# A change to a kernel

A Trainium2 kernel in Tile. Each change is traced through the code before it is run; then its result is given, and at the end why.

## The reference

~~~python
import jax, jax.numpy as jnp
from jax import lax
import numpy as np
D_MODEL = 2048
BATCH = 1
SEQ = 256
DEPTH = 2
GRID_W = 64
HEAD_DIM = 128
NA_HEADS = D_MODEL // HEAD_DIM
NA_WIN_ROWS = 8
NA_WIN_COLS = 16
DIL_GROUPS = ((128, 1), (512, 4), (2048, 16))
DIL_HEADS = 8
ROPE_THETA = 500000.0
ROPE_DIM = HEAD_DIM // 4
D_FF = 4 * D_MODEL
N_MIXERS = 2
BLOCK_Q = 128
EPS = 1e-6
NEG = -1e30
kernel_name = "hybrid_natten_dilated_encoder"
def rms_norm(x, g):
    xf = x.astype(jnp.float32)
    y = xf * lax.rsqrt(jnp.mean(xf * xf, axis=-1, keepdims=True) + EPS)
    return (y * g.astype(jnp.float32)).astype(x.dtype)
def sq_relu_mlp(h, w1, w2):
    return jnp.square(jax.nn.relu(h @ w1)) @ w2
def neighbourhood_attention(h, w_qkv, rpb, w_o):
    B, T, _ = h.shape
    rows = T // GRID_W
    kh = min(NA_WIN_ROWS, rows)
    kw = NA_WIN_COLS
    qkv = (h @ w_qkv).reshape(B, rows, GRID_W, 3, NA_HEADS, HEAD_DIM)
    q = qkv[:, :, :, 0] * (HEAD_DIM ** -0.5)
    k = qkv[:, :, :, 1]
    v = qkv[:, :, :, 2]
    cols = np.arange(GRID_W)
    col_start = np.clip(cols - kw // 2, 0, GRID_W - kw)
    col_mask = (cols[None, :] >= col_start[:, None]) & (cols[None, :] < col_start[:, None] + kw)
    col_idx = np.clip(cols[None, :] - cols[:, None] + NA_WIN_COLS - 1, 0, 2 * NA_WIN_COLS - 2)
    rpb_cols = rpb[:, :, col_idx].transpose(0, 2, 1, 3)
    mask = jnp.asarray(col_mask)[:, None, :]
    def one_row(r):
        rs = jnp.clip(r - kh // 2, 0, rows - kh)
        q_r = lax.dynamic_index_in_dim(q, r, axis=1, keepdims=False)
        k_r = lax.dynamic_slice_in_dim(k, rs, kh, axis=1)
        v_r = lax.dynamic_slice_in_dim(v, rs, kh, axis=1)
        row_off = rs + jnp.arange(kh) - r
        bias = jnp.take(rpb_cols, row_off + NA_WIN_ROWS - 1, axis=2)
        s = jnp.einsum('bqhd,brwhd->bhqrw', q_r, k_r).astype(jnp.float32)
        s = s + bias.astype(jnp.float32)[None]
        s = jnp.where(mask, s, NEG)
        p = jax.nn.softmax(s, axis=(-2, -1))
        return jnp.einsum('bhqrw,brwhd->bqhd', p.astype(v.dtype), v_r)
    out = lax.map(one_row, jnp.arange(rows))
    out = out.transpose(1, 0, 2, 3, 4).reshape(B, T, NA_HEADS * HEAD_DIM)
    return out @ w_o
def apply_partial_rotary(x, cos, sin):
    half = ROPE_DIM // 2
    x1 = x[..., :half]
    x2 = x[..., half:ROPE_DIM]
    return jnp.concatenate([x1 * cos - x2 * sin, x2 * cos + x1 * sin, x[..., ROPE_DIM:]], axis=-1)
def banded_attention(q, k, v, half):
    L, hd = q.shape[-2], q.shape[-1]
    lead = q.shape[:-2]
    nl = len(lead)
    qb = min(BLOCK_Q, L)
    nb = -(-L // qb)
    pad = nb * qb - L
    qp = jnp.pad(q, [(0, 0)] * nl + [(0, pad), (0, 0)]).reshape(*lead, nb, qb, hd)
    kp = jnp.pad(k, [(0, 0)] * nl + [(half, half + pad), (0, 0)])
    vp = jnp.pad(v, [(0, 0)] * nl + [(half, half + pad), (0, 0)])
    idx = np.arange(nb)[:, None] * qb + np.arange(qb + 2 * half)[None, :]
    kb = jnp.take(kp, idx, axis=-2)
    vb = jnp.take(vp, idx, axis=-2)
    qpos = np.arange(nb)[:, None] * qb + np.arange(qb)[None, :]
    kpos = idx - half
    valid = ((np.abs(kpos[:, None, :] - qpos[:, :, None]) <= half)
             & (kpos[:, None, :] >= 0) & (kpos[:, None, :] < L))
    s = jnp.einsum('...nqd,...nkd->...nqk', qp, kb).astype(jnp.float32)
    s = jnp.where(jnp.asarray(valid), s, NEG)
    lse = jax.nn.logsumexp(s, axis=-1)
    p = jnp.exp(s - lse[..., None])
    o = jnp.einsum('...nqk,...nkd->...nqd', p.astype(v.dtype), vb)
    o = o.reshape(*lead, nb * qb, hd)[..., :L, :]
    lse = lse.reshape(*lead, nb * qb)[..., :L]
    return o, lse
def dilated_attention(h, w_qkv, w_o):
    B, T, _ = h.shape
    G = len(DIL_GROUPS)
    qkv = (h @ w_qkv).reshape(B, T, G, 3, DIL_HEADS, HEAD_DIM)
    pos = jnp.arange(T, dtype=jnp.float32)
    inv_freq = ROPE_THETA ** (-jnp.arange(0, ROPE_DIM, 2, dtype=jnp.float32) / ROPE_DIM)
    ang = pos[:, None] * inv_freq[None, :]
    cos = jnp.cos(ang)[:, None, :].astype(h.dtype)
    sin = jnp.sin(ang)[:, None, :].astype(h.dtype)
    outs, lses = [], []
    for g, (window, dil) in enumerate(DIL_GROUPS):
        L = T // dil
        n_side = (window // 2) // dil
        def split(t):
            return t.reshape(B, L, dil, DIL_HEADS, HEAD_DIM).transpose(0, 3, 2, 1, 4)
        q = apply_partial_rotary(qkv[:, :, g, 0], cos, sin) * (HEAD_DIM ** -0.5)
        k = apply_partial_rotary(qkv[:, :, g, 1], cos, sin)
        v = qkv[:, :, g, 2]
        o, lse = banded_attention(split(q), split(k), split(v), n_side)
        outs.append(o.transpose(0, 3, 2, 1, 4).reshape(B, T, DIL_HEADS, HEAD_DIM))
        lses.append(lse.transpose(0, 3, 2, 1).reshape(B, T, DIL_HEADS))
    wts = jax.nn.softmax(jnp.stack(lses, axis=0), axis=0)
    o = jnp.einsum('gbth,gbthd->bthd', wts.astype(h.dtype), jnp.stack(outs, axis=0))
    return o.reshape(B, T, DIL_HEADS * HEAD_DIM) @ w_o
def setup_inputs(seed: int = 0) -> dict:
    key = jax.random.key(seed)
    ks = jax.random.split(key, 16)
    f32 = jnp.float32
    G = len(DIL_GROUPS)
    def w(k, shape, fan_in):
        return jax.random.normal(k, shape, f32) * (fan_in ** -0.5)
    def gain(k):
        return 1.0 + 0.02 * jax.random.normal(k, (D_MODEL,), f32)
    return {
        "x": jax.random.normal(ks[0], (BATCH, SEQ, D_MODEL), f32),
        "na_norm": gain(ks[1]),
        "na_wqkv": w(ks[2], (D_MODEL, 3 * NA_HEADS * HEAD_DIM), D_MODEL),
        "na_rpb": 0.1 * jax.random.normal(ks[3], (NA_HEADS, 2 * NA_WIN_ROWS - 1, 2 * NA_WIN_COLS - 1), f32),
        "na_wo": w(ks[4], (NA_HEADS * HEAD_DIM, D_MODEL), NA_HEADS * HEAD_DIM),
        "ffn0_norm": gain(ks[5]),
        "ffn0_w1": w(ks[6], (D_MODEL, D_FF), D_MODEL),
        "ffn0_w2": w(ks[7], (D_FF, D_MODEL), D_FF),
        "dil_norm": gain(ks[8]),
        "dil_wqkv": w(ks[9], (D_MODEL, G * 3 * DIL_HEADS * HEAD_DIM), D_MODEL),
        "dil_wo": w(ks[10], (DIL_HEADS * HEAD_DIM, D_MODEL), DIL_HEADS * HEAD_DIM),
        "ffn1_norm": gain(ks[11]),
        "ffn1_w1": w(ks[12], (D_MODEL, D_FF), D_MODEL),
        "ffn1_w2": w(ks[13], (D_FF, D_MODEL), D_FF),
        "final_norm": gain(ks[14]),
    }
def reference(x, na_norm, na_wqkv, na_rpb, na_wo, ffn0_norm, ffn0_w1, ffn0_w2,
              dil_norm, dil_wqkv, dil_wo, ffn1_norm, ffn1_w1, ffn1_w2, final_norm):
    mixer_norms = (na_norm, dil_norm)
    ffns = ((ffn0_norm, ffn0_w1, ffn0_w2), (ffn1_norm, ffn1_w1, ffn1_w2))
    for i in range(DEPTH):
        m = i % N_MIXERS
        hn = rms_norm(x, mixer_norms[m])
        if m == 0:
            x = x + neighbourhood_attention(hn, na_wqkv, na_rpb, na_wo)
        else:
            x = x + dilated_attention(hn, dil_wqkv, dil_wo)
        g, w1, w2 = ffns[i]
        x = x + sq_relu_mlp(rms_norm(x, g), w1, w2)
    return rms_norm(x, final_norm)
_drawn_inputs = setup_inputs
def setup_inputs(seed=0):
    import zlib
    import numpy as np
    out = dict(_drawn_inputs(seed))
    spreads = {}
    factors = {'na_norm': 7.214,
     'na_rpb': 2.717,
     'ffn0_norm': 2.935,
     'dil_norm': 8.0,
     'ffn1_norm': 12.824,
     'final_norm': 7.816}
    for name, (base, spread) in spreads.items():
        noise = np.random.default_rng([zlib.crc32(name.encode()), seed]).standard_normal(out[name].shape)
        drawn = base * np.exp(spread * noise) if base else spread * noise
        out[name] = __import__('jax').numpy.asarray(drawn.astype(out[name].dtype))
    for name, factor in factors.items():
        out[name] = (out[name] * factor).astype(out[name].dtype)
    return out
~~~

## The kernel

This version passes the check below. Parts that the changes do not touch are left out, as marked.

~~~python
from contextlib import ExitStack
import concourse.bass as bass
import concourse.tile as tile
from concourse import mybir
from concourse.masks import make_identity
from concourse._compat import with_exitstack
F32 = mybir.dt.float32
F32R = mybir.dt.float32r
AF = mybir.ActivationFunctionType
ALU = mybir.AluOpType
AX = mybir.AxisListType
P = 128
T = 256
D = 2048
KT = D // P
NB = D // 512
HD = 128
DFF = 8192
EPS = 1e-6
SCALE = HD ** -0.5
GRID_W = 64
ROWS = T // GRID_W
RPB = 15 * 31
class Step:
    def __init__(self, src, quarters):
        self.src = src
        self.quarters = quarters
        self.evac = []
        self.tasks = [[] for _ in range(4)]
        self.post = []
@with_exitstack
def tile_encoder(ctx: ExitStack, tc: tile.TileContext, ins, out):
    nc = tc.nc
    const = ctx.enter_context(tc.tile_pool(name="const", bufs=1))
    wpool = ctx.enter_context(tc.tile_pool(name="wpool", bufs=3))
    hlpool = ctx.enter_context(tc.tile_pool(name="hlpool", bufs=4))
    big = ctx.enter_context(tc.tile_pool(name="big", bufs=9))
    mid = ctx.enter_context(tc.tile_pool(name="mid", bufs=9))
    tmp = ctx.enter_context(tc.tile_pool(name="tmp", bufs=2))
    small = ctx.enter_context(tc.tile_pool(name="small", bufs=4))
    ps_acc = ctx.enter_context(tc.tile_pool(name="ps_acc", bufs=3, space=bass.MemoryType.PSUM))
    ps_misc = ctx.enter_context(tc.tile_pool(name="ps_misc", bufs=2, space=bass.MemoryType.PSUM))
    ctx.enter_context(tc.manual_schedule())
    x = const.tile([P, 2, D], F32, name="x")
    ident = const.tile([P, P], F32, name="ident")
    make_identity(nc, ident)
    warm = const.tile([P, 1], F32, name="warm")
    nc.vector.memset(warm, 1.0)
    nc.scalar.copy(warm, warm)
    gT = const.tile([P, 4, KT], F32, name="gT")
    namask = const.tile([P, GRID_W], F32, name="namask")
    rope_c = const.tile([32, T], F32, name="rope_c")
    rope_s = const.tile([32, T], F32, name="rope_s")
    x_in = ins["x"].rearrange("(t p) d -> p t d", p=P)
    steps = []
    def load(i):
        if i >= len(steps):
            return
        s = steps[i]
        s.w = wpool.tile([P, 4, 512], F32, name="w", tag="w")
        s.hi, s.lo = [None] * 2, [None] * 2
        if i:
            nc.sync.dma_start(s.w, s.src)
    def load_half(i, u):
        nc.sync.dma_start(steps[i].w[:, 2 * u:2 * u + 2, :], steps[i].src[:, 2 * u:2 * u + 2, :])
    def prep(i, u):
        if i >= len(steps):
            return
        s = steps[i]
        hi = hlpool.tile([P, 2, 512], F32R, name="wh", tag="wh")
        lo = hlpool.tile([P, 2, 512], F32R, name="wl", tag="wl")
        part = s.w[:, 2 * u:2 * u + 2, :]
        if i:
            split(hi, lo, part)
        else:
            for a in range(2):
                split(hi[:, a], lo[:, a], part[:, a])
        s.hi[u], s.lo[u] = hi, lo
    def block(w, k, c):
        return w[4 * k * P:4 * (k + 1) * P, c:c + 512].rearrange("(a p) n -> p a n", p=P)
    def split(dst_hi, dst_lo, src):
        nc.scalar.copy(dst_hi, src)
        nc.vector.tensor_tensor(out=dst_lo, in0=src, in1=dst_hi.bitcast(F32), op=ALU.subtract)
    def three(o, left, right, start, stop):
        nc.tensor.matmul(o, left[0], right[0], start=start, stop=False)
        nc.tensor.matmul(o, left[0], right[1], start=False, stop=False)
        nc.tensor.matmul(o, left[1], right[0], start=False, stop=stop)
    def gemm_cols(w, col, xT, nk, done):
        acc = {}
        made = []
        for k in range(nk):
            def quarter(s, n, k=k):
                if k == 0:
                    if s is steps[0]:
                        n = (0, 2, 1, 3)[n]
                    if n % 2 == 0:
                        acc[n // 2] = ps_acc.tile([P, 2, 512], F32, name="acc", tag="acc")
                    js, parts = range(n // 2 * 2, n // 2 * 2 + 2), range(n % 2 * 2, n % 2 * 2 + 2)
                else:
                    js, parts = range(4), (n,)
                for j in js:
                    o = acc[j // 2][:, j % 2, :]
                    cs = slice(j * P, (j + 1) * P)
                    for a in parts:
                        xt = xT[k][:, a]
                        first = k == 0 and a == 0
                        last = k == nk - 1 and a == 3
                        nc.tensor.matmul(o, s.hi[a // 2][:, a % 2, cs], xt.rearrange("p h t -> p (h t)"),
                                         start=first, stop=False)
                        nc.tensor.matmul(o[:, :T], s.lo[a // 2][:, a % 2, cs], xt[:, 0, :],
                                         start=False, stop=last)
            s = Step(block(w, k, col), quarter)
            steps.append(s)
            made.append(s)
        for j in range(2):
            def ev(j=j):
                b = tmp.tile([P, 2, T], F32, name="b", tag="b", bufs=2)
                nc.scalar.copy(b, acc[j][:, :, T:])
                z = tmp.tile([P, 2, T], F32, name="z", tag="z", bufs=2)
                nc.vector.tensor_tensor(out=z, in0=acc[j][:, :, :T], in1=b, op=ALU.add)
                acc[("z", j)] = z
            made[-1].evac.append(ev)
        made[-1].post.append(lambda: done([acc[("z", j)] for j in range(2)]))
        return made
    def products(o, s, xt, a, ts_, start, stop):
        xh, xl = xt[:, a, 0, ts_], xt[:, a, 1, ts_]
        wh, wl = s.hi[a // 2][:, a % 2, :], s.lo[a // 2][:, a % 2, :]
        nc.tensor.matmul(o, xh, wh, start=start, stop=False)
        nc.tensor.matmul(o, xh, wl, start=False, stop=False)
        nc.tensor.matmul(o, xl, wh, start=False, stop=stop)
    def gemm_rows(w, col, xT, ks, acc, first_k, last_k, apart=False):
        made = []
        for k in ks:
            def quarter(s, a, k=k):
                if k == first_k and a == 0:
                    tiles = [ps_acc.tile([P, 2, 512], F32, name="acc", tag="acc") for _ in range(1 + apart)]
                    for tb in range(2):
                        acc[tb] = tiles[tb * apart][:, tb, :]
                for tb in range(2):
                    products(acc[tb], s, xT[k], a, slice(tb * P, (tb + 1) * P),
                             k == first_k and a == 0, k == last_k and a == 3)
            s = Step(block(w, k, col), quarter)
            steps.append(s)
            made.append(s)
        return made
    class Norm:
        def __init__(self, n, perm):
            self.n, self.perm = n, perm
            self.xT = [None] * NB
            self.ss = small.tile([P, 2, NB], F32, name="ss", tag="ss", bufs=2)
        def squares(self, c):
            for tb in range(2):
                junk = tmp.tile([P, 512], F32, name="junk", tag="p", bufs=5)
                nc.scalar.activation(junk, x[:, tb, c * 512:(c + 1) * 512], AF.Square,
                                     accum_out=self.ss[:, tb, c:c + 1])
        def transposes(self, c, half):
            self.tp = ps_misc.tile([P, 2, T], F32, name="misc", tag="misc")
            for a in range(2):
                kt = 4 * c + 2 * half + a
                for tb in range(2):
                    nc.tensor.transpose(self.tp[:, a, tb * P:(tb + 1) * P], x[:, tb, kt * P:(kt + 1) * P], ident)
        def parts(self, c, half):
            if half == 0:
                self.xT[c] = big.tile([P, 4, 2, T], F32R, name="xT", tag="big")
            xT = self.xT[c]
            for which, a in [(which, 2 * half + a) for which in ("hi", "lo") for a in range(2)]:
                src = self.tp[:, a % 2, :]
                hi, lo = xT[:, a, 0, :], xT[:, a, 1, :]
                if self.perm:
                    src = src.rearrange("p (j s r) -> p r s j", s=4, r=4)
                    hi = hi.rearrange("p (r s j) -> p r s j", s=4, r=4)
                    lo = lo.rearrange("p (r s j) -> p r s j", s=4, r=4)
                g = gT[:, self.n, 4 * c + a:4 * c + a + 1]
                if which == "hi":
                    nc.scalar.activation(hi, src, AF.Copy, scale=g)
                elif self.perm:
                    gx = tmp.tile([P, T], F32, name="gx", tag="p", bufs=5)
                    nc.vector.tensor_scalar(out=gx.rearrange("p (r s j) -> p r s j", s=4, r=4), in0=src,
                                            scalar1=g, scalar2=None, op0=ALU.mult)
                    nc.vector.tensor_tensor(out=xT[:, a, 1, :], in0=gx, in1=xT[:, a, 0, :].bitcast(F32),
                                            op=ALU.subtract)
                else:
                    nc.vector.scalar_tensor_tensor(out=lo, in0=src, scalar=g, in1=hi.bitcast(F32),
                                                   op0=ALU.mult, op1=ALU.subtract)
        def rstd(self):
            r = rsqrt_mean(self.ss)
            self.r = r
            self.rw = tmp.tile([P, 2, P], F32, name="rw", tag="p", bufs=5)
            nc.vector.tensor_copy(self.rw, r.unsqueeze(2).to_broadcast([P, 2, P]))
        def rows(self):
            self.bc_ps = ps_misc.tile([P, 2, T], F32, name="misc", tag="misc")
            for tb in range(2):
                nc.tensor.matmul(self.bc_ps[:, 0, tb * P:(tb + 1) * P], self.rw[:, tb, :], ident,
                                 start=True, stop=True)
        def rows_out(self):
            self.bc = small.tile([P, T], F32, name="rbc", tag="rbc", bufs=2)
            src, dst = self.bc_ps[:, 0, :], self.bc
            if self.perm:
                src = src.rearrange("p (j s r) -> p r s j", s=4, r=4)
                dst = dst.rearrange("p (r s j) -> p r s j", s=4, r=4)
            nc.vector.tensor_copy(dst, src)
        def cols(self):
            self.r_ps = ps_misc.tile([P, 2, T], F32, name="misc", tag="misc")
            for tb in range(2):
                nc.tensor.matmul(self.r_ps[:, 0, 2 * tb:2 * tb + 2], self.bc[:, tb * P:(tb + 1) * P],
                                 ident[:, 0:2], start=True, stop=True)
        def cols_out(self):
            self.r = small.tile([P, 2], F32, name="rstd", tag="rstd", bufs=2)
            nc.vector.tensor_copy(self.r, self.r_ps[:, 0, 0:4].rearrange("p (t u) -> p t u", u=2)[:, :, 0])
    def rsqrt_mean(ss):
        a = small.tile([P, 2], F32, name="ms", tag="ms", bufs=2)
        nc.vector.tensor_reduce(out=a, in_=ss, op=ALU.add, axis=AX.X)
        nc.vector.tensor_scalar(out=a, in0=a, scalar1=1.0 / D, scalar2=EPS, op0=ALU.mult, op1=ALU.add)
        r = small.tile([P, 2], F32, name="rstd", tag="rstd", bufs=2)
        nc.scalar.sqrt(r, a)
        nc.vector.reciprocal(r, r)
        u = small.tile([P, 2], F32, name="ru", tag="ru", bufs=2)
        nc.vector.tensor_tensor(out=u, in0=r, in1=r, op=ALU.mult)
        nc.vector.tensor_tensor(out=u, in0=u, in1=a, op=ALU.mult)
        nc.vector.tensor_scalar(out=u, in0=u, scalar1=-0.5, scalar2=1.5, op0=ALU.mult, op1=ALU.add)
        nc.vector.tensor_tensor(out=r, in0=r, in1=u, op=ALU.mult)
        return r
    def add_rows(made, col_block, acc, norm, chunk_done):
        cs = slice(col_block * 512, (col_block + 1) * 512)
        if norm is not None and norm() in fin and col_block == NB - 1:
            return
        for tb in range(2):
            made[-1].evac.append(lambda tb=tb: nc.vector.tensor_tensor(
                out=x[:, tb, cs], in0=x[:, tb, cs], in1=acc[tb], op=ALU.add))
        if norm is not None:
            made[-1].post.append(lambda: norm().squares(col_block))
        if chunk_done is not None:
            chunk_done(made[-1], col_block)
    later = []
    late = []
    def run_late():
        if late:
            late.pop(0)()
    fin = []
    def at(i, pe=None, post=None, quarter=1):
        later.append((i, pe, post, quarter))
    def pending_norm(get):
        def chunk_done(step, c):
            i = steps.index(step)
            for half in range(2):
                at(i + 1, lambda half=half: get().transposes(c, half), lambda half=half: get().parts(c, half),
                   quarter=1 + half)
            if c == NB - 1:
                at(i, None, lambda: get().rstd())
                at(i + 2, lambda: get().rows(), lambda: get().rows_out())
                if get().perm:
                    at(i + 3, lambda: get().cols(), lambda: get().cols_out())
        return chunk_done
    norms = [Norm(0, False), None, None, None]
    n0 = norms[0]
    na_oT = [None] * 4
    rpb = ins["rpb"]
    def split_v(acc, r):
        hi = mid.tile([P, 2, 512], F32R, name="v", tag="mid")
        lo = mid.tile([P, 2, 512], F32R, name="v", tag="mid")
        for tb in range(2):
            nc.scalar.activation(hi[:, tb, :], acc[tb], AF.Copy, scale=r[:, tb:tb + 1])
        for tb in range(2):
            nc.vector.scalar_tensor_tensor(out=lo[:, tb, :], in0=acc[tb], scalar=r[:, tb:tb + 1],
                                           in1=hi[:, tb, :].bitcast(F32), op0=ALU.mult, op1=ALU.subtract)
        return hi, lo
    class NaHeads:
        def __init__(self, c):
            self.c = c
        def load_bias(self, h):
            if h == 0:
                self.bias = big.tile([P, 4, 6, GRID_W], F32, name="bias", tag="big")
            for e in range(2):
                nc.sync.dma_start(self.bias[e * GRID_W:(e + 1) * GRID_W, h],
                                  bass.AP(rpb.tensor, (self.c * 4 + h) * RPB + (5 - e) * 31 - 48,
                                          [[1, GRID_W], [31, 6], [1, GRID_W]]))
        def mask_bias(self):
            v = self.bias.rearrange("p h o c -> p (h o) c")
            nc.vector.tensor_tensor(out=v, in0=v, in1=namask.unsqueeze(1).to_broadcast([P, 24, GRID_W]),
                                    op=ALU.add)
        def qk(self, which):
            t = [mid.tile([P, 4, T], F32R, name="qk", tag="mid") for _ in range(2)]
            setattr(self, which, t)
            scale = SCALE if which == "q" else 1.0
            def done(zs):
                for z in zs:
                    nc.vector.scalar_tensor_tensor(
                        out=z, in0=z, scalar=scale, in1=n0.bc.unsqueeze(1).to_broadcast([P, 2, T]),
                        op0=ALU.mult, op1=ALU.mult)
                for j, z in enumerate(zs):
                    split(t[0][:, 2 * j:2 * j + 2, :], t[1][:, 2 * j:2 * j + 2, :], z)
            return done
        def v_out(self, acc):
            self.v = split_v(acc, n0.r)
        def s1_pe(self, h):
            s = ps_misc.tile([P, 2, T], F32, name="misc", tag="misc")
            self.s = s
            for tb in range(2):
                three(s[:, tb, :], [q[:, h, tb * P:(tb + 1) * P] for q in self.q],
                      [k[:, h, :] for k in self.k], True, True)
        def s1_post(self, h):
            p = tmp.tile([P, 2, T], F32, name="p", tag="p", bufs=5)
            for tb in range(2):
                nc.vector.tensor_tensor(out=p[:, tb, :].rearrange("p (r c) -> p r c", c=GRID_W),
                                        in0=self.s[:, tb, :].rearrange("p (r c) -> p r c", c=GRID_W),
                                        in1=self.bias[:, h, 2 - 2 * tb:6 - 2 * tb, ::-1], op=ALU.add)
            softmax(p)
            setattr(self, f"p{h}", p)
        def s2_pe(self, h):
            pt = ps_misc.tile([P, 2, T], F32, name="misc", tag="misc")
            self.pt = pt
            p = getattr(self, f"p{h}")
            for kt in range(2):
                for tb in range(2):
                    nc.tensor.transpose(pt[:, kt, tb * P:(tb + 1) * P], p[:, tb, kt * P:(kt + 1) * P], ident)
        def s2_post(self, h):
            t = [tmp.tile([P, 2, T], F32R, name="pT", tag="p", bufs=5) for _ in range(2)]
            split(t[0], t[1], self.pt)
            setattr(self, f"pT{h}", t)
        def s3_pe(self, h):
            o = ps_misc.tile([P, 2, T], F32, name="misc", tag="misc")
            self.o = o
            pT = getattr(self, f"pT{h}")
            for kt in range(2):
                three(o[:, 0, :], [v[:, kt, h * P:(h + 1) * P] for v in self.v], [t[:, kt, :] for t in pT],
                      kt == 0, kt == 1)
        def s3_post(self, h):
            if na_oT[self.c] is None:
                na_oT[self.c] = big.tile([P, 4, 2, T], F32R, name="oT", tag="big")
            t = na_oT[self.c]
            split(t[:, h, 0, :], t[:, h, 1, :], self.o[:, 0, :])
    def softmax(p):
        m = small.tile([P, 2], F32, name="m", tag="m")
        nc.vector.tensor_reduce(out=m, in_=p, op=ALU.max, axis=AX.X, negate=True)
        z = small.tile([P, 2], F32, name="sum", tag="sum")
        for tb in range(2):
            nc.scalar.activation(p[:, tb, :], p[:, tb, :], AF.Exp, bias=m[:, tb:tb + 1],
                                 accum_out=z[:, tb:tb + 1])
        nc.vector.reciprocal(z, z)
        for tb in range(2):
            nc.vector.tensor_scalar(out=p[:, tb, :], in0=p[:, tb, :], scalar1=z[:, tb:tb + 1], scalar2=None,
                                    op0=ALU.mult)
    wqkv = ins["na_wqkv"]
    NA_TASKS = ("s1", 0), ("s1", 1), ("s2", 0), ("s1", 2), ("s3", 0), ("s2", 1), ("s1", 3), ("s3", 1), \
        ("s2", 2), ("s3", 2), ("s2", 3), ("s3", 3)
    for c in range(4):
        H = NaHeads(c)
# ... lines 348 to 354 left out
        acc = {}
# ... lines 356 to 359 left out
        for n, (task, h) in enumerate(NA_TASKS):
            at(i + 1 + n, lambda H=H, h=h, task=task: getattr(H, task + "_pe")(h),
               lambda H=H, h=h, task=task: getattr(H, task + "_post")(h))
    def rows_apart(pair, xT, acc, finish):
        for tb, s in enumerate(pair):
            def quarter(s, n, tb=tb):
                for a in (n % 2 * 2, n % 2 * 2 + 1):
                    products(acc[tb], pair[n // 2], xT[2 + n // 2], a, slice(tb * P, (tb + 1) * P),
                             False, n == 3 and a == 3)
            s.quarters = quarter
            s.evac.append(lambda tb=tb: finish(tb, acc))
    def out_rows(w, xT, nk, norm, chunk_done, order=None):
        accs = [{} for _ in range(NB)]
        last = norm is not None and norm() in fin
        order = order or [(c, k) for c in range(NB) for k in range(nk)]
        for c, k in order:
            made = gemm_rows(w, c * 512, xT, [k], accs[c], 0, nk - 1, apart=last and c == NB - 1)
            if k == nk - 1:
                add_rows(made, c, accs[c], norm, chunk_done)
        if last:
            rows_apart(steps[-2:], xT, accs[-1], fin[0].finish)
    def begin_norm(n, perm):
        norms[n] = Norm(n, perm)
        return pending_norm(lambda: norms[n])
    out_rows(ins["na_wo"], na_oT, 4, lambda: norms[1], begin_norm(1, False),
             [(c, k) for c in range(3) for k in range(3)] + [(c, 3) for c in range(3)] + [(3, k) for k in range(4)])
    def ffn(norm, w1, w2, next_norm, next_done):
        for g in range(4):
            hT = [None] * 4
            for c in range(4):
                def done(zs, c=c, hT=hT):
                    t = hT[c] = big.tile([P, 4, 2, T], F32R, name="hT", tag="big")
                    for z in zs:
                        nc.vector.scalar_tensor_tensor(
                            out=z, in0=z, scalar=0.0, in1=norm.bc.unsqueeze(1).to_broadcast([P, 2, T]),
                            op0=ALU.max, op1=ALU.mult)
                        nc.scalar.activation(z, z, AF.Square)
                    for j, z in enumerate(zs):
                        split(t[:, 2 * j:2 * j + 2, 0, :], t[:, 2 * j:2 * j + 2, 1, :], z)
                gemm_cols(w1, (4 * g + c) * 512, norm.xT, 4, done)
            w2g = w2[g * D:(g + 1) * D, :]
            last = g == 3
            out_rows(w2g, hT, 4, next_norm if last else None, next_done if last else None)
# ... lines 403 to 406 left out
    def make_rope():
        dm = mid.tile([P, 2, 512], F32, name="dmask", tag="mid")
        nc.scalar.dma_start(dm, ins["dmask"].rearrange("p (t k) -> p t k", t=2))
        rope["mask"] = dm
        for which, scale in (("q", SCALE), ("k", 1.0)):
            a = tmp.tile([P, T], F32, name="ra", tag="ra" + which, bufs=1)
            b = tmp.tile([32, T], F32, name="rb", tag="rb" + which, bufs=1)
            nc.vector.tensor_scalar(out=a, in0=n2.bc, scalar1=scale, scalar2=None, op0=ALU.mult)
            nc.vector.tensor_tensor(out=b, in0=a[:32], in1=rope_s, op=ALU.mult)
            nc.vector.tensor_tensor(out=a[:32], in0=a[:32], in1=rope_c, op=ALU.mult)
            rope[which] = (a, b)
    SWAP = [(i + 16) % 32 for i in range(32)]
    class DilHeads:
        def __init__(self, hh):
            self.hh = hh
            self.q, self.k, self.v, self.sc = {}, {}, {}, {}
        def qk(self, which, g):
            dt = F32R if g == 0 else F32
            t = [mid.tile([P, 4, T], dt, name="qk", tag="mid") for _ in range(2 if g == 0 else 1)]
            getattr(self, which)[g] = t
            a, b = rope[which]
            def turn(j, z):
                o = z if g == 0 else t[0][:, 2 * j:2 * j + 2, :]
                sh = tmp.tile([32, 2, T], F32, name="sh", tag="p", bufs=5)
                nc.vector.stream_shuffle(sh, z[:32], SWAP)
                nc.vector.tensor_tensor(out=sh, in0=sh, in1=b.unsqueeze(1).to_broadcast([32, 2, T]), op=ALU.mult)
                nc.vector.tensor_tensor(out=o, in0=z, in1=a.unsqueeze(1).to_broadcast([P, 2, T]), op=ALU.mult)
                nc.vector.tensor_tensor(out=o[:32], in0=o[:32], in1=sh, op=ALU.add)
            def parts(j, z):
                if g == 0:
                    split(t[0][:, 2 * j:2 * j + 2, :], t[1][:, 2 * j:2 * j + 2, :], z)
            def done(zs):
                late.append(lambda: turn(0, zs[0]))
                late.append(lambda: [turn(1, zs[1]), parts(0, zs[0])])
                late.append(lambda: parts(1, zs[1]))
            return done
        def v_out(self, g, acc):
            if g == 0:
                self.v[g] = split_v(acc, n2.r)
                return
            t = mid.tile([P, 2, 512], F32, name="v", tag="mid")
            self.v[g] = t
            for tb in range(2):
                nc.scalar.activation(t[:, tb, :], acc[tb], AF.Copy, scale=n2.r[:, tb:tb + 1])
        def s1_pe(self, h, g):
            s = ps_misc.tile([P, 2, T], F32, name="misc", tag="misc")
            self.s = s
            n = T if g == 0 else P
            for tb in range(2):
                blk = slice(tb * P, (tb + 1) * P)
                keys = slice(0, T) if g == 0 else blk
                q, k = [t[:, h, blk] for t in self.q[g]], [t[:, h, keys] for t in self.k[g]]
                if g == 0:
                    three(s[:, tb, :], q, k, True, True)
                else:
                    nc.tensor.matmul(s[:, tb, :n], q[0], k[0], start=True, stop=True)
        def s1_post(self, h, g):
            if h % 2 == 0 and g == 0:
                self.sc[h // 2] = big.tile([P, 2, 2, 512], F32, name="sc", tag="big")
            p = self.sc[h // 2][:, h % 2]
            ks = (slice(0, 256), slice(256, 384), slice(384, 512))[g]
            n = T if g == 0 else P
            nc.vector.tensor_tensor(out=p[:, :, ks], in0=self.s[:, :, :n], in1=rope["mask"][:, :, ks], op=ALU.add)
            if g == 2:
                softmax(p)
        def s2_pe(self, h):
            p = self.sc[h // 2][:, h % 2]
            self.pt = [ps_misc.tile([P, 2, T], F32, name="misc", tag="misc") for _ in range(2)]
            for tb in range(2):
                blk = slice(tb * P, (tb + 1) * P)
                for kt in range(2):
                    nc.tensor.transpose(self.pt[0][:, kt, blk], p[:, tb, kt * P:(kt + 1) * P], ident)
                for g in (1, 2):
                    nc.tensor.transpose(self.pt[1][:, g - 1, blk], p[:, tb, (g + 1) * P:(g + 2) * P], ident)
        def s2_post(self, h):
            pT = mid.tile([P, 4, T], F32R, name="dpT", tag="mid")
            hi, lo = pT[:, 0:2, :], pT[:, 2:4, :]
            t = tmp.tile([P, 2, T], F32, name="dpTd", tag="p", bufs=5)
            split(hi, lo, self.pt[0])
            nc.scalar.copy(t, self.pt[1])
            setattr(self, f"pT{h}", (hi, lo, t))
        def s3_pe(self, h):
            o = ps_misc.tile([P, 2, T], F32, name="misc", tag="misc")
            self.o = o
            hi, lo, pT = getattr(self, f"pT{h}")
            hs = slice(h * P, (h + 1) * P)
            for kt in range(2):
                three(o[:, 0, :], [v[:, kt, hs] for v in self.v[0]], [hi[:, kt, :], lo[:, kt, :]], kt == 0, False)
            for g in (1, 2):
                for tb in range(2):
                    blk = slice(tb * P, (tb + 1) * P)
                    nc.tensor.matmul(o[:, 0, blk], self.v[g][:, tb, hs], pT[:, g - 1, blk], start=False,
                                     stop=(g == 2 and tb == 1))
        def s3_post(self, h):
            if dil_oT[self.hh] is None:
                dil_oT[self.hh] = big.tile([P, 4, 2, T], F32R, name="oT", tag="big")
            t = dil_oT[self.hh]
            src = self.o[:, 0, :].rearrange("p (r s j) -> p j s r", r=4, s=4)
            hi = t[:, h, 0, :].rearrange("p (j s r) -> p j s r", r=4, s=4)
            lo = t[:, h, 1, :].rearrange("p (j s r) -> p j s r", r=4, s=4)
            nc.scalar.copy(hi, src)
            nc.vector.tensor_tensor(out=lo, in0=src, in1=hi.bitcast(F32), op=ALU.subtract)
    wd = ins["dil_wqkv"]
    at(len(steps) + 2, None, make_rope)
    for hh in range(2):
        H = DilHeads(hh)
# ... lines 513 to 533 left out
    class Final:
        perm = False
        def __init__(self):
            self.ss = small.tile([P, 2, NB], F32, name="ss", tag="ss", bufs=2)
            self.part = small.tile([P, 2], F32, name="part", tag="part", bufs=1)
            self.o_v = out.rearrange("(t p) d -> p t d", p=P)
        def load(self):
            self.g = big.tile([P, D], F32, name="gf", tag="big")
            nc.scalar.dma_start(self.g, ins["final_norm"].to_broadcast([P, D]))
        def halve(self):
            nc.vector.tensor_scalar(out=self.g, in0=self.g, scalar1=-0.5, scalar2=None, op0=ALU.mult)
        def square(self, c, tb):
            cs = slice(c * 512, (c + 1) * 512)
            junk = tmp.tile([P, 512], F32, name="junk", tag="p", bufs=5)
            nc.scalar.activation(junk, x[:, tb, cs], AF.Square, accum_out=self.ss[:, tb, c:c + 1])
        def times_gain(self, c, tb):
            cs = slice(c * 512, (c + 1) * 512)
            nc.vector.tensor_tensor(out=x[:, tb, cs], in0=x[:, tb, cs], in1=self.g[:, cs], op=ALU.mult)
        def squares(self, c):
            for tb in range(2):
                self.square(c, tb)
                self.times_gain(c, tb)
            if c == NB - 2:
                nc.vector.tensor_reduce(out=self.part, in_=self.ss[:, :, :NB - 1], op=ALU.add, axis=AX.X)
                nc.vector.tensor_scalar(out=self.part, in0=self.part, scalar1=1.0 / D, scalar2=EPS,
                                        op0=ALU.mult, op1=ALU.add)
        def finish(self, tb, acc):
            cs = slice((NB - 1) * 512, D)
            nc.vector.tensor_tensor(out=x[:, tb, cs], in0=x[:, tb, cs], in1=acc[tb], op=ALU.add)
            self.square(NB - 1, tb)
            ms = small.tile([P, 1], F32, name="fms", tag="fms", bufs=2)
            nc.vector.tensor_scalar(out=ms, in0=self.ss[:, tb, NB - 1:], scalar1=1.0 / D,
                                    scalar2=self.part[:, tb:tb + 1], op0=ALU.mult, op1=ALU.add)
            r = small.tile([P, 1], F32, name="fr", tag="fr", bufs=2)
            nc.scalar.sqrt(r, ms)
            nc.vector.reciprocal(r, r)
            u = small.tile([P, 1], F32, name="fu", tag="fu", bufs=2)
            nc.vector.scalar_tensor_tensor(out=u, in0=r, scalar=ms, in1=r, op0=ALU.mult, op1=ALU.mult)
            nc.vector.scalar_tensor_tensor(out=r, in0=u, scalar=-3.0, in1=r, op0=ALU.add, op1=ALU.mult)
            for c in range(NB):
                cs = slice(c * 512, (c + 1) * 512)
                if c == 0:
                    nc.vector.tensor_scalar(out=x[:, tb, cs], in0=x[:, tb, cs], scalar1=r, scalar2=None,
                                            op0=ALU.mult)
                elif c == NB - 1:
                    nc.vector.scalar_tensor_tensor(out=x[:, tb, cs], in0=x[:, tb, cs], scalar=r, in1=self.g[:, cs],
                                                   op0=ALU.mult, op1=ALU.mult)
                else:
                    nc.scalar.activation(x[:, tb, cs], x[:, tb, cs], AF.Copy, scale=r)
                nc.sync.dma_start(self.o_v[:, tb, cs], x[:, tb, cs])
    fin.append(Final())
    at(len(steps) + 100, None, fin[0].load)
    at(len(steps) + 104, None, fin[0].halve)
    ffn(norms[3], ins["ffn1_w1"], ins["ffn1_w2"], lambda: fin[0], None)
    for i, pe, post, q in later:
        if pe is None:
            steps[i].post.append(post)
        else:
            steps[i].tasks[q].append((pe, post))
    def load_x(begin, end):
        nc.sync.dma_start(x[:, :, begin:end], x_in[:, :, begin:end])
    nc.scalar.dma_start(gT, ins["gains"].rearrange("p (n k) -> p n k", k=KT))
    load(0)
    for u in range(2):
        load_x(256 * u, 256 * (u + 1))
        load_half(0, u)
    load_x(512, 1024)
    load(1)
    load_x(1024, 1536)
    load(2)
    load_x(1536, 2048)
    nc.scalar.dma_start(namask, ins["namask"])
    nc.scalar.dma_start(rope_c, ins["rope_c"])
    nc.scalar.dma_start(rope_s, ins["rope_s"])
    for half in range(2):
        n0.transposes(0, half)
        n0.parts(0, half)
        prep(0, half)
    load(3)
    for c in range(1, 4):
        for half in range(2):
            steps[c - 1].tasks[int(c > 1) + half].insert(0, (lambda c=c, half=half: n0.transposes(c, half),
                                                lambda c=c, half=half: n0.parts(c, half)))
    for c in range(NB):
        steps[(0, 1, 1, 2)[c]].post.append(lambda c=c: n0.squares(c))
    steps[2].post.append(n0.rstd)
    steps[3].tasks[3].append((n0.rows, n0.rows_out))
    for i, s in enumerate(steps):
        if i == 1:
            load(4)
        for n in range(4):
            s.quarters(s, n)
            for pe, post in s.tasks[n]:
                pe()
            if n == 1 and i > 2:
                prep(i + 2, 0)
            for pe, post in s.tasks[n]:
                post()
            if n == 1:
                run_late()
            if i == 0 and n in (1, 2):
                prep(1, n - 1)
            if i in (1, 2) and n == 2:
                prep(i + 2, 0)
        for f in s.evac:
            f()
        if i == 0:
            prep(2, 0)
        prep(i + 2, 1)
        load(i + 5)
        for f in s.post:
            f()
        run_late()
        if i < len(steps) - 2:
            s.w = s.hi = s.lo = None
_WEIGHTS = ["na_wqkv", "na_wo", "ffn0_w1", "ffn0_w2", "dil_wqkv", "dil_wo", "ffn1_w1", "ffn1_w2"]
def _constants():
    import numpy as np
    c = np.arange(GRID_W)
    start = np.clip(c - 8, 0, GRID_W - 16)
    ok = (c[None, :] >= start[:, None]) & (c[None, :] < start[:, None] + 16)
    na = np.where(ok, 0.0, -1e30).astype(np.float32)[:, ::-1]
    na = np.ascontiguousarray(np.concatenate([na, na], axis=0))
    i = np.arange(T)
    tok = (i // 64) + 4 * ((i // 16) % 4) + 16 * (i % 16)
    dm = np.full((T, 512), -1e30, np.float32)
    dm[:, :256][np.abs(tok[:, None] - tok[None, :]) <= 64] = 0.0
    for tb in range(2):
        q = tok[tb * P:(tb + 1) * P]
        for n, dil in ((0, 4), (1, 16)):
            same = (q[:, None] % dil) == (q[None, :] % dil)
            dm[tb * P:(tb + 1) * P, 256 + n * P:256 + (n + 1) * P][same] = 0.0
    dm = np.ascontiguousarray(dm.reshape(2, P, 512).transpose(1, 0, 2).reshape(P, 1024))
    inv = np.float32(500000.0) ** (-np.arange(0, 32, 2, dtype=np.float32) / np.float32(32))
    ang = tok.astype(np.float32)[None, :] * inv.astype(np.float32)[:, None]
    cos, sin = np.cos(ang).astype(np.float32), np.sin(ang).astype(np.float32)
    return {
        "namask": na,
        "dmask": dm,
        "rope_c": np.ascontiguousarray(np.concatenate([cos, cos], axis=0)),
        "rope_s": np.ascontiguousarray(np.concatenate([-sin, sin], axis=0)),
    }
def kernel(**inputs):
    import numpy as np
    import concourse.bacc as bacc
    from concourse.bass_utils import run_bass_kernel_spmd
    data = {name: np.ascontiguousarray(inputs[name]) for name in _WEIGHTS}
    data["x"] = np.ascontiguousarray(inputs["x"]).reshape(T, D)
    gains = [np.asarray(inputs[n]).reshape(KT, P).T for n in ("na_norm", "ffn0_norm", "dil_norm", "ffn1_norm")]
    data["gains"] = np.ascontiguousarray(np.concatenate(gains, axis=1))
    data["final_norm"] = np.ascontiguousarray(inputs["final_norm"]).reshape(1, D)
    data["rpb"] = np.ascontiguousarray(np.asarray(inputs["na_rpb"])[:, :, ::-1]).reshape(16, RPB)
    data.update(_constants())
    nc = bacc.Bacc("TRN2", target_bir_lowering=False, num_devices=1)
    ins = {
        name: nc.dram_tensor(f"in_{name}_dram", a.shape, mybir.dt.from_np(a.dtype), kind="ExternalInput").ap()
        for name, a in data.items()
    }
    out = nc.dram_tensor("out_0_dram", (T, D), F32, kind="ExternalOutput").ap()
    with tile.TileContext(nc) as tc:
        tile_encoder(tc, ins, out)
    r = run_bass_kernel_spmd(nc, [{f"in_{name}_dram": a for name, a in data.items()}], core_ids=[0])
    return r.results[0]["out_0_dram"].reshape(1, T, D)
~~~

## The check

Each version is built for the chip and then run in the instruction-level simulator with its race detector on. The run must end, and the outputs must be finite and agree with the reference within bounds. A version can fail by a data race, a semaphore race, a deadlock, NaN or inf, wrong values, a read of memory that it has not written, or a refusal by the build. The simulator fills memory that was never written with NaN and refuses most reads of bytes that still belong to an earlier tile. Tile gives a tile its slot at its first write; tiles of one tag take their slots in the order in which the code first writes them, while other ready work may be reordered; a deadlock over slots is found when the kernel is built.

## Change 1, to the kernel above

~~~diff
--- before.py
+++ after.py
@@ -46,7 +46,6 @@
     make_identity(nc, ident)
     warm = const.tile([P, 1], F32, name="warm")
     nc.vector.memset(warm, 1.0)
-    nc.scalar.copy(warm, warm)
     gT = const.tile([P, 4, KT], F32, name="gT")
     namask = const.tile([P, GRID_W], F32, name="namask")
     rope_c = const.tile([32, T], F32, name="rope_c")
@@ -59,23 +58,17 @@
         s = steps[i]
         s.w = wpool.tile([P, 4, 512], F32, name="w", tag="w")
         s.hi, s.lo = [None] * 2, [None] * 2
-        if i:
-            nc.sync.dma_start(s.w, s.src)
-    def load_half(i, u):
-        nc.sync.dma_start(steps[i].w[:, 2 * u:2 * u + 2, :], steps[i].src[:, 2 * u:2 * u + 2, :])
+        for rows in ([slice(a, a + 1) for a in range(4)] if i == 0 else [slice(0, 4)]):
+            nc.sync.dma_start(s.w[:, rows], s.src[:, rows])
     def prep(i, u):
         if i >= len(steps):
             return
         s = steps[i]
         hi = hlpool.tile([P, 2, 512], F32R, name="wh", tag="wh")
         lo = hlpool.tile([P, 2, 512], F32R, name="wl", tag="wl")
-        part = s.w[:, 2 * u:2 * u + 2, :]
+        s.hi[u], s.lo[u] = hi, lo
         if i:
-            split(hi, lo, part)
-        else:
-            for a in range(2):
-                split(hi[:, a], lo[:, a], part[:, a])
-        s.hi[u], s.lo[u] = hi, lo
+            split(hi, lo, s.w[:, 2 * u:2 * u + 2, :])
     def block(w, k, c):
         return w[4 * k * P:4 * (k + 1) * P, c:c + 512].rearrange("(a p) n -> p a n", p=P)
     def split(dst_hi, dst_lo, src):
@@ -90,14 +83,13 @@
         made = []
         for k in range(nk):
             def quarter(s, n, k=k):
+                js, parts = range(4), (n,)
                 if k == 0:
-                    if s is steps[0]:
-                        n = (0, 2, 1, 3)[n]
-                    if n % 2 == 0:
-                        acc[n // 2] = ps_acc.tile([P, 2, 512], F32, name="acc", tag="acc")
-                    js, parts = range(n // 2 * 2, n // 2 * 2 + 2), range(n % 2 * 2, n % 2 * 2 + 2)
-                else:
-                    js, parts = range(4), (n,)
+                    if s is not steps[0]:
+                        js, parts = range(n // 2 * 2, n // 2 * 2 + 2), range(n % 2 * 2, n % 2 * 2 + 2)
+                    for j in js:
+                        if j % 2 == 0 and parts[0] == 0:
+                            acc[j // 2] = ps_acc.tile([P, 2, 512], F32, name="acc", tag="acc")
                 for j in js:
                     o = acc[j // 2][:, j % 2, :]
                     cs = slice(j * P, (j + 1) * P)
@@ -212,14 +204,51 @@
         nc.vector.tensor_reduce(out=a, in_=ss, op=ALU.add, axis=AX.X)
         nc.vector.tensor_scalar(out=a, in0=a, scalar1=1.0 / D, scalar2=EPS, op0=ALU.mult, op1=ALU.add)
         r = small.tile([P, 2], F32, name="rstd", tag="rstd", bufs=2)
+        rsqrt(r, a, small.tile([P, 2], F32, name="ru", tag="ru", bufs=2))
+        return r
+    def rsqrt(r, a, u):
         nc.scalar.sqrt(r, a)
         nc.vector.reciprocal(r, r)
-        u = small.tile([P, 2], F32, name="ru", tag="ru", bufs=2)
         nc.vector.tensor_tensor(out=u, in0=r, in1=r, op=ALU.mult)
         nc.vector.tensor_tensor(out=u, in0=u, in1=a, op=ALU.mult)
         nc.vector.tensor_scalar(out=u, in0=u, scalar1=-0.5, scalar2=1.5, op0=ALU.mult, op1=ALU.add)
         nc.vector.tensor_tensor(out=r, in0=r, in1=u, op=ALU.mult)
-        return r
+    class FirstNorm(Norm):
+        def __init__(self):
+            self.n, self.perm = 0, False
+            self.xT, self.src = [None] * NB, [None] * NB
+        def load(self, c, queue):
+            self.src[c] = mid.tile([P, 4, T], F32, name="xs", tag="mid")
+            for rows in ([slice(a, a + 1) for a in range(4)] if c == 0 else [slice(0, 4)]):
+                queue.dma_start(self.src[c][:, rows], ins["xT"].rearrange("p (c a t) -> p c a t", c=NB, a=4)[:, c, rows])
+        def part(self, c, a):
+            if a == 0:
+                self.xT[c] = big.tile([P, 4, 2, T], F32R, name="xT", tag="big")
+            hi, lo = self.xT[c][:, a, 0, :], self.xT[c][:, a, 1, :]
+            g = gT[:, 0, 4 * c + a:4 * c + a + 1]
+            nc.scalar.activation(hi, self.src[c][:, a], AF.Copy, scale=g)
+            nc.vector.scalar_tensor_tensor(out=lo, in0=self.src[c][:, a], scalar=g, in1=hi.bitcast(F32),
+                                           op0=ALU.mult, op1=ALU.subtract)
+        def squares(self, c):
+            sq = mid.tile([P, 4, T], F32, name="sq", tag="mid")
+            nc.scalar.square(sq, self.src[c])
+            if c:
+                nc.vector.tensor_tensor(out=self.sum, in0=self.sum, in1=sq, op=ALU.add)
+            else:
+                self.sum = sq
+        def ones(self):
+            self.one = tmp.tile([P, P], F32, name="ones", tag="p", bufs=5)
+            nc.vector.memset(self.one, 1.0)
+        def rows(self):
+            self.ss_ps = ps_misc.tile([P, 2, T], F32, name="misc", tag="misc")
+            for a in range(4):
+                nc.tensor.matmul(self.ss_ps[:, 0, :], self.one, self.sum[:, a], start=(a == 0), stop=(a == 3))
+        def rows_out(self):
+            self.bc = small.tile([P, T], F32, name="rbc", tag="rbc", bufs=2)
+            ms = tmp.tile([P, T], F32, name="ms", tag="p", bufs=5)
+            nc.vector.tensor_scalar(out=ms, in0=self.ss_ps[:, 0, :], scalar1=1.0 / D, scalar2=EPS,
+                                    op0=ALU.mult, op1=ALU.add)
+            rsqrt(self.bc, ms, tmp.tile([P, T], F32, name="ru", tag="p", bufs=5))
     def add_rows(made, col_block, acc, norm, chunk_done):
         cs = slice(col_block * 512, (col_block + 1) * 512)
         if norm is not None and norm() in fin and col_block == NB - 1:
@@ -251,7 +280,7 @@
                 if get().perm:
                     at(i + 3, lambda: get().cols(), lambda: get().cols_out())
         return chunk_done
-    norms = [Norm(0, False), None, None, None]
+    norms = [FirstNorm(), None, None, None]
     n0 = norms[0]
     na_oT = [None] * 4
     rpb = ins["rpb"]
@@ -585,39 +614,39 @@
     at(len(steps) + 100, None, fin[0].load)
     at(len(steps) + 104, None, fin[0].halve)
     ffn(norms[3], ins["ffn1_w1"], ins["ffn1_w2"], lambda: fin[0], None)
+    def load_x(c):
+        nc.sync.dma_start(x[:, :, c * 512:(c + 1) * 512], x_in[:, :, c * 512:(c + 1) * 512])
+    for c in range(NB):
+        at(6 + c, None, lambda c=c: load_x(c))
+        if c:
+            at(c - 1, None, lambda c=c: [n0.part(c, a) for a in range(4)])
+        at(c, None, lambda c=c: n0.squares(c))
+    at(2, None, n0.ones)
+    at(3, n0.rows, n0.rows_out, quarter=3)
+    at(5, n0.cols, n0.cols_out)
     for i, pe, post, q in later:
         if pe is None:
             steps[i].post.append(post)
         else:
             steps[i].tasks[q].append((pe, post))
-    def load_x(begin, end):
-        nc.sync.dma_start(x[:, :, begin:end], x_in[:, :, begin:end])
+    n0.load(0, nc.scalar)
     nc.scalar.dma_start(gT, ins["gains"].rearrange("p (n k) -> p n k", k=KT))
     load(0)
-    for u in range(2):
-        load_x(256 * u, 256 * (u + 1))
-        load_half(0, u)
-    load_x(512, 1024)
-    load(1)
-    load_x(1024, 1536)
-    load(2)
-    load_x(1536, 2048)
+    for c in range(1, NB):
+        n0.load(c, nc.sync)
+        if c < 3:
+            load(c)
+    nc.scalar.copy(warm, warm)
     nc.scalar.dma_start(namask, ins["namask"])
     nc.scalar.dma_start(rope_c, ins["rope_c"])
     nc.scalar.dma_start(rope_s, ins["rope_s"])
-    for half in range(2):
-        n0.transposes(0, half)
-        n0.parts(0, half)
-        prep(0, half)
+    prep(0, 0)
+    prep(0, 1)
+    s = steps[0]
+    for a in range(4):
+        n0.part(0, a)
+        split(s.hi[a // 2][:, a % 2], s.lo[a // 2][:, a % 2], s.w[:, a])
     load(3)
-    for c in range(1, 4):
-        for half in range(2):
-            steps[c - 1].tasks[int(c > 1) + half].insert(0, (lambda c=c, half=half: n0.transposes(c, half),
-                                                lambda c=c, half=half: n0.parts(c, half)))
-    for c in range(NB):
-        steps[(0, 1, 1, 2)[c]].post.append(lambda c=c: n0.squares(c))
-    steps[2].post.append(n0.rstd)
-    steps[3].tasks[3].append((n0.rows, n0.rows_out))
     for i, s in enumerate(steps):
         if i == 1:
             load(4)
@@ -625,16 +654,14 @@
             s.quarters(s, n)
             for pe, post in s.tasks[n]:
                 pe()
-            if n == 1 and i > 2:
+            if i == 0 and n in (1, 2):
+                prep(1, n - 1)
+            elif n == 1:
                 prep(i + 2, 0)
             for pe, post in s.tasks[n]:
                 post()
             if n == 1:
                 run_late()
-            if i == 0 and n in (1, 2):
-                prep(1, n - 1)
-            if i in (1, 2) and n == 2:
-                prep(i + 2, 0)
         for f in s.evac:
             f()
         if i == 0:
@@ -679,6 +706,7 @@
     from concourse.bass_utils import run_bass_kernel_spmd
     data = {name: np.ascontiguousarray(inputs[name]) for name in _WEIGHTS}
     data["x"] = np.ascontiguousarray(inputs["x"]).reshape(T, D)
+    data["xT"] = np.ascontiguousarray(data["x"].T.reshape(KT, P, T).transpose(1, 0, 2)).reshape(P, KT * T)
     gains = [np.asarray(inputs[n]).reshape(KT, P).T for n in ("na_norm", "ffn0_norm", "dil_norm", "ffn1_norm")]
     data["gains"] = np.ascontiguousarray(np.concatenate(gains, axis=1))
     data["final_norm"] = np.ascontiguousarray(inputs["final_norm"]).reshape(1, D)
~~~

### Trace

1. Hunks in order.
- `warm`: the copy moves behind the first DMA triggers.
- `load`: step 0's weight tile is filled by four row DMAs, tag `w`; `load_half` goes.
- `prep`: for step 0 it only makes the `wh`/`wl` tiles.
- `gemm_cols`: step 0 runs all four `j` for one part per quarter, tag `acc`.
- `rsqrt` is factored out of `rsqrt_mean`.
- New `FirstNorm`: tags `mid` (`xs`, `sq`), `big`, `p` (`ones`, `ms`, `ru`), `misc`, `rbc`.
- `norms[0]` becomes a `FirstNorm`.
- Schedule: `load_x` at steps 6 to 9, parts and squares at steps 0 to 3, `ones` at 2, `rows` at 3, `cols` at 5.
- Prologue reordered; old transposes and `rstd` removed.
- The main loop calls `prep(i + 2, 0)` at n == 1 for all i > 0.
- Host: a new input `xT`.

2. `warm` is written by the memset before it is copied, so its move leaves the read defined. In `load(0)`, `rows` takes `slice(0, 1)` to `slice(3, 4)`, covering all 2048 elements per partition; other steps use `slice(0, 4)`. Each later split of `s.w[:, a]` reads the DMA of the same row. Closed.

3. Step 0 weights. `prep(0, 0)` and `prep(0, 1)` set `s.hi[u], s.lo[u] = hi, lo`, and the prologue writes `s.hi[a // 2][:, a % 2]` for a = 0..3: all four halves, before the first quarter. For i > 0, `split(hi, lo, s.w[:, 2 * u:2 * u + 2, :])` fills the same regions as before.

4. Step 0 quarters. n = 0 gives js 0..3, parts (0,); j = 0 and 2 make `acc[0]` and `acc[1]`, two of the three `ps_acc` buffers. `first = k == 0 and a == 0` starts each j's own 512-column bank once. n = 1..3 only accumulate; `parts[0] == 0` is false, so no tile is remade. For another k == 0 step, n = 0 and n = 2 have `parts[0] == 0`, with one even j each. Each bank receives one start before its accumulation; the Trainium skill's PSUM page requires the first matmul of a group to clear the bits over the bank, and here each group has a bank alone. Closed.

5. Do the `wh` slots (4) close a cycle? Order: 0a, 0b, 1a, 1b (step 0, n = 1 and 2), 2a, 2b at the end of step 0, then 3a at step 1, n = 1. 3a takes the slot of 1a. In step 1, k = 1, so n = 0 and n = 1 use parts 0 and 1, both in `hi[0]`; `s.quarters(s, 1)` is emitted before `prep(3, 0)`. Steps 2 and 3 behave alike: 4a replaces 2a and 5a replaces 3a after their last readers. At a k == 0 step such as 4, part 0 is read again at n = 2; the write of 6a waits for that PE work, which needs only splits and an accumulator already freed by earlier evacuations. No cycle appears.

6. New layout. Host `xT` puts row `k * 128 + p` of the transposed x at partition p, block k; with k = 4c + a the rearrange `p (c a t)` selects exactly that. `part` takes gain column `4 * c + a`, which matches. `xT[0]` is made in the prologue; `part(c, ...)` for c = 1..3 runs in the post of step c - 1, before step c multiplies it. Hi/lo destinations are SBUF, engines ScalarE and VectorE, legal.

7. `mid` slots (9). First writes: xs 0..3 in the prologue, sq at steps 0, 1, 2. If step 3 ends q, its `done` writes two tiles, reaching nine; the next sq then takes the slot of xs 0, whose readers are `part(0, a)` and `squares(0)`, all emitted earlier. The lines that build the head steps are left out, but nothing printed makes these releases wait on later work. Tag `p` gains three short-lived tiles in five slots. No growth in pool size arises from these tiles: each is at most the existing slot of its tag.

8. Sum of squares: who writes `self.sum` before `rows` reads it? The calls are:
`at(c, None, lambda c=c: n0.squares(c))` for c = 0, 1, 2, 3, and
`at(3, n0.rows, n0.rows_out, quarter=3)`.
With `pe is None` the call goes to `steps[i].post`; `rows` goes to `steps[3].tasks[3]`.
Trips of the main loop:
- step 0 post: `self.sum = sq` (chunk 0).
- step 1 post: adds chunk 1.
- step 2 post: adds chunk 2, then `ones`.
- step 3, n = 3: `pe()` runs `rows`, reading `self.sum` with chunks 0 to 2; `post()` runs `rows_out` and makes `self.bc`.
- step 3 `for f in s.post: f()`: only now `squares(3)` adds chunk 3.
Could the scheduler put the add first? The matmul precedes the write in code, so the dependency is write-after-read: the add waits for the matmul. The result is thus the same on every schedule.

9. Does any later code repair it? `cols` at step 5 reads `self.bc`, already computed, and `cols_out` derives `n0.r` from it. Neither `rows` nor `rows_out` runs again for n0. So both `n0.bc` and `n0.r` use 1536 of 2048 squares divided by `D` = 2048.

10. Size of the error. x is standard normal, so the mean square comes out near 0.75 instead of 1, and the reciprocal root near 1.155. q, k and v are each about 15% large: logits before bias grow by about 1.33, and the neighbourhood output by about 15% besides the changed softmax. The residual `x + attention` is not scale-free, because x itself keeps its scale, and the FFN output is added to the oversized residual, so the final norm does not cancel it. Splitting operands into hi and lo parts shows a kernel aimed near fp32 accuracy. All values stay finite.

11. Remaining places. `rows` writes `ss_ps[:, 0, :]` with four fp32 matmuls, start at a = 0; with all-ones weights every partition gets the column sum, so `bc` is a valid broadcast. `cols` multiplies by `ident[:, 0:2]`, picking rows 0 and 1 of `bc`, written in step 3. `rsqrt` has matching [P, T] operands, and the sqrt input is positive. `load_x` fills x at steps 6 to 9; the attention heads work from `xT`, and the printed reads of x start with `add_rows` on `na_wo`, after all heads' steps. `nc.scalar.square` is a method not used before in the printed code; Square is a ScalarE function, and no printed line denies the wrapper.

12. Weighing: the build and memory traces show no earlier stop, apart from slight doubt over the `square` wrapper. The missing last chunk is certain, follows from fixed code order, is tracked correctly as a dependency, and so raises no race or NaN. The forecast is finite output that disagrees with the reference, because `rows` at step 3 precedes `squares(3)` in the post of step 3.

Verdict before the run: it gives wrong values (chance of passing: 4 in 100).

### Result

The version gave wrong values.

~~~text
output 0 (1, 256, 2048): relative error 4.530e-01 (under 2e-2 is asked for); farthest at (0, 235, 972): -0.9047918319702148 for 21.69831657409668
~~~

## Trying a fix

Step 8 found this fault: `rows` reads `self.sum` before `squares(3)` adds its chunk. The message's relative error 4.530e-01, against 2e-2, fits q and k enlarged before the softmax. Repair: put `squares(3)` in step 2's post, since `done` may need `n0.bc` in step 3's post.

~~~diff
--- before.py
+++ after.py
@@ -621,5 +621,5 @@
         if c:
             at(c - 1, None, lambda c=c: [n0.part(c, a) for a in range(4)])
-        at(c, None, lambda c=c: n0.squares(c))
+        at(min(c, 2), None, lambda c=c: n0.squares(c))
     at(2, None, n0.ones)
     at(3, n0.rows, n0.rows_out, quarter=3)
~~~

The post of step 2 now holds `squares(2)`, then `part(3, a)` and `squares(3)`, all before `rows`, so all 2048 squares reach `n0.bc` and `n0.r`. Four `xs` and four `sq` tiles make eight of the nine `mid` slots, and later tiles wait only on readers already emitted. The `xs` load of chunk 3 is already awaited by `part(3, a)` there. A second fault hidden by the large error remains possible, though none shows in the printed lines. Chance of passing: 92 in 100.

The patched version passed the check.

The pass confirms that with `squares(3)` in step 2's post the output meets the 2e-2 bound; the patched version was not run on a chip. The patch cures the fault: all 2048 squares enter the sum before `rows` reads it. It gives up only the placement of that work behind step 3's quarters. Its reason for leaving `rows` alone, that `done` may need `n0.bc` in step 3's post, rests partly on left-out lines.

## Why change 1 failed

The rule comes from the code: a read sees only the additions issued before it. The late add is write-after-read, so correct synchronisation keeps the wrong order, and a chip would compute the same short sum.

Before the change, `steps[(0, 1, 1, 2)[c]].post` put the last `squares` in the post of step 2, and `steps[2].post.append(n0.rstd)` stood behind it. `rows` in step 3 therefore read a root built from all four chunks.

The trace in hindsight. The forecast was right. Step 8 decided it by walking steps 0 to 3 and finding `squares(3)` behind `rows`; step 9 showed that nothing recomputes `n0.bc` or `n0.r`. The recount agrees: 1536/2048 = 0.75, its reciprocal root is 1.155, and 1.155 squared is 1.33. Step 7's "If step 3 ends q" and step 11's claim about the heads rest on left-out lines. The first run settles the doubt over `nc.scalar.square` and slots, since the version built and ran to its end. It also settles that the error exceeds 2e-2, which step 10 argued without a figure for the final output; 0.453 is well above the initial 15%. Gains multiplied by 7.214 make large logits, which likely explains the growth; the share of each stage was not run. The patched version no longer has the late chunk, and its pass shows no second fault behind it in this check.

To carry over. When a running sum is moved into a deferred schedule, list the step and phase of each contribution and of its reader, because a post of the same step comes after that step's quarter tasks. Dependency tracking keeps that order and does not complete the sum.
